# A change to a kernel

A Trainium2 kernel in raw Bass. Each change is traced through the code before it is run; then its result is given, and at the end why.

## The inputs

From the reference program:

~~~python
D_MODEL = 1024
BATCH = 1
SEQ = 256
DEPTH = 2
DEC_BATCH = 8
DEC_SEQ = 1
PAST_LEN = 1024
PAGE_SIZE = 128
N_A_LAYERS = DEPTH // 2
N_B_LAYERS = DEPTH - N_A_LAYERS
CHUNK = 128
D_A = D_MODEL
A_GROUPS = 8
A_GROUP_DIM = D_A // A_GROUPS
N_HEADS = 8
HEAD_DIM = D_MODEL // (2 * N_HEADS)
V_DIM = 2 * HEAD_DIM
ROT_DIM = HEAD_DIM // 4
ROPE_THETA = 500000.0
Q_BLOCK = 128
N_EXPERTS = 16
N_EXPERT_GROUPS = 4
EXPERTS_PER_GROUP = N_EXPERTS // N_EXPERT_GROUPS
TOP_K = 2
D_EXPERT = 512
DEEPNORM_ALPHA = (2 * DEPTH) ** 0.25
DEEPNORM_BETA = (8 * DEPTH) ** -0.25
LN_EPS = 1e-5
kernel_name = 'yoco_gmlp_diffattn_moe_step'
~~~

The reference program's inputs, by name, type and shape:

~~~text
x_prompt: float32 [1, 256, 1024]
x_sample: float32 [8, 1, 1024]
cache_k: float32 [80, 128, 8, 2, 64]
cache_v: float32 [80, 128, 8, 128]
page_table: int32 [8, 8]
c_prompt: float32 [1, 1024]
c_sample: float32 [8, 1024]
ada_w: float32 [2, 1024, 6144]
ada_b: float32 [2, 6144]
ln_g: float32 [2, 2, 1024]
ln_b: float32 [2, 2, 1024]
a_w_in: float32 [1, 1024, 2048]
a_ln_g: float32 [1, 1024]
a_ln_b: float32 [1, 1024]
a_w_s: float32 [1, 8, 128, 128]
a_b_s: float32 [1, 8, 128]
a_w_out: float32 [1, 1024, 1024]
kv_w_k: float32 [1024, 1024]
kv_w_v: float32 [1024, 1024]
b_w_q: float32 [1, 1024, 1024]
b_lam_q1: float32 [1, 64]
b_lam_k1: float32 [1, 64]
b_lam_q2: float32 [1, 64]
b_lam_k2: float32 [1, 64]
b_subln_g: float32 [1, 128]
b_w_o: float32 [1, 1024, 1024]
router_w: float32 [1024, 16]
router_bias: float32 [16]
moe_w_gate: float32 [2, 16, 1024, 512]
moe_w_up: float32 [2, 16, 1024, 512]
moe_w_down: float32 [2, 16, 512, 1024]
~~~

## The kernel

This version passes the check below. Parts that the changes do not touch are left out, as marked.

~~~python
import math
from contextlib import ExitStack, contextmanager
import numpy as np
import concourse.bass as bass
from concourse import mybir
F32 = mybir.dt.float32
I32 = mybir.dt.int32
ALU = mybir.AluOpType
ACT = mybir.ActivationFunctionType
AX = mybir.AxisListType
P = 128
D = 1024
C = D // P
TP = 256
NB = 8
T = TP + NB
DEPTH = 2
NE = 16
EG = 4
FE = 512
FB = FE // P
H = 8
HD = 64
# ... lines 24 to 27 left out
ROT = HD // 4
ALPHA = (2 * DEPTH) ** 0.25
EPS = 1e-5
LAM_INIT = 0.8 - 0.6 * math.exp(-0.3 * 1)
NEG = -1e30
# ... lines 33 to 41 stand in the diff
    k[:, K_ID:K_ID + P] = np.eye(P)
    half = ROT // 2
    for c in range(2):
        for i in range(half):
            a, b = c * HD + i, c * HD + half + i
# ... lines 47 to 64 stand in the diff
        self.sem, self.n, self.turn = sem, 0, None
    def add(self, k=1):
        self.n += k
        return self.value()
    def value(self, back=0):
        v = self.n - back
        return v if self.turn is None else self.turn + v
@contextmanager
def turns(eng, count, per):
    before = {t: t.n for t in per}
# ... lines 75 to 80 left out
        t.turn = None
        t.n = before[t] + k * count
def build(nc, a, o):
    with ExitStack() as ctx:
        def sb(name, shape, dt=F32):
            return ctx.enter_context(nc.sbuf_tensor(name, shape, dt))
        def sem(name):
            return ctx.enter_context(nc.semaphore(name))
        wring = sb("wring", [P, SLOTS, TILE])
        kst = sb("kst", [P, K_N])
# ... lines 91 to 99 stand in the diff
        wsT = sb("wsT", [P, 8, P])
        bsb = sb("bsb", [P, 8, P])
        ws00 = sb("ws00", [P, 8])
        rw = sb("rw", [P, C, NE])
# ... lines 104 to 112 stand in the diff
        lgT = sb("lgT", [NE, T])
        lg = sb("lg", [P, 3, NE])
        score = sb("score", [P, 3, NE])
        sel = sb("sel", [P, 3, NE])
        top = [sb(f"top{i}", [P, 3, NE]) for i in range(2)]
# ... lines 118 to 133 stand in the diff
        mrow = mrows[0:NR, :].rearrange("p (b n) -> p b n", b=2)
        psc = mrows[:, :].rearrange("p (j c s) -> p j c s", j=2, c=2)
# ... lines 136 to 139 left out
        smx = lamx[:, 2:4, :].rearrange("p a d -> p (a d)")
        wnew = lamx[:, 2, :].rearrange("p (b h) -> p b h", b=NB)
# ... lines 142 to 149 stand in the diff
        sS, sE = tokB[:, 0, :], tokB[:, 1, :]
        ksm = ws[:, :, :].rearrange("p g n -> p (g n)")
        osb = bsb[:, :, :].rearrange("p g n -> p (g n)")
        qtok = wsT[:, :, :].rearrange("p g n -> p (g n)")
        pj = [ctx.enter_context(nc.psum_tensor(f"pj{i}", [P, 512], F32)) for i in range(NBANK)]
        tb = [ctx.enter_context(nc.psum_tensor(f"tb{i}", [P, 512], F32)) for i in range(2)]
        st = [ctx.enter_context(nc.psum_tensor(f"st{i}", [P, T], F32)) for i in range(2)]
# ... lines 157 to 159 left out
        stored = {n: sem(f"{n}_stored") for n in ("cv", "kp", "ks", "vp", "vs", "yp", "ys")}
        pool_own = sem("pool_own")
        ws_masked = sem("ws_masked")
        c_silu = sem("c_silu")
        pj_done, pj_evac = sem("pj_done"), sem("pj_evac")
        tb_done, tb_evac = sem("tb_done"), sem("tb_evac")
        st_done = sem("st_done")
        dve_own = sem("dve_own")
        op_ready = sem("op_ready")
        act_in = sem("act_in")
# ... lines 170 to 176 stand in the diff
        @block.tensor
        def _(pe):
            g, b, sd = Tally(pj_done), Tally(tb_done), Tally(st_done)
            op, an, sqn = Tally(op_ready), Tally(a_ready), Tally(sq_ready)
            loads = [0] * SLOTS
            banks = [0]
            def loaded(s, k=1, turn=0):
                loads[s] += 16 * k
                pe.wait_ge(slot_in[s], turn + loads[s])
            def operand():
                pe.wait_ge(op_ready, op.add())
            def squares():
                pe.wait_ge(sq_ready, sqn.add())
            def group(rows, n, pairs):
# ... lines 191 to 199 left out
            def small(parts):
                if b.n >= 2:
                    pe.wait_ge(tb_evac, b.value(1))
                bank = tb[b.n % 2]
                for (rows, c0, n), fn in parts:
                    m = fn(bank[0:rows, c0:c0 + n])
                m.then_inc(tb_done, 1)
                b.add()
            def emptied():
                pe.wait_ge(tb_evac, b.value())
            def tr(src, rows=P):
                return lambda dst: pe.transpose(dst, src, ident[0:rows, 0:rows])
            def mm(lhsT, rhs, start=True, stop=True):
                return lambda dst: pe.matmul(dst, lhsT, rhs, start=start, stop=stop)
            def project(s, src, turn=0):
                loaded(s, turn=turn)
                w = wring[:, s, :].rearrange("p (k n) -> p k n", n=512)
                for f in range(4):
# ... lines 218 to 224 stand in the diff
            def norm(src):
                stat(src, 0)
                squares()
                stat(sqT, 1)
            def to_tokens(src):
                for q in range(2):
                    small([((NB, c * P, P), tr(src[:, 4 * q + c, TP:T])) for c in range(4)])
                for j in range(2):
                    for q in range(2):
                        small([((P, c * P, P), tr(src[:, 4 * q + c, j * P:(j + 1) * P])) for c in range(4)])
# ... lines 235 to 281 left out
            def moe(l):
                operand()
# ... lines 284 to 316 stand in the diff
            operand()
            for s in (0, 1, 3, 4):
# ... lines 319 to 407 left out
        def _(sp):
# ... lines 409 to 412 left out
            def load(s, src, groups, n=512):
                if free[s]:
                    sp.wait_ge(*free[s])
                sp.dma_start(slot(s, n), src).then_inc(slot_in[s], 16)
                done[0] += groups
                free[s] = (pj_done, done[0])
# ... lines 419 to 428 left out
            sp.dma_start(vrow[V_SUB:V_SUB + 1, :], a["b_subln_g"]).then_inc(rows_in, 16)
            sp.dma_start(arow, a["ada_b"].rearrange("l (c p) -> (l c) p", p=P)).then_inc(rows_in, 16)
            sp.dma_start(tokB[:], a["x_prompt"][0].rearrange("(j p) d -> p j d", p=P)).then_inc(x_in, 16)
            sp.dma_start(tokA[0:NB, 2, :], a["x_sample"].rearrange("b t d -> (b t) d")).then_inc(x_in, 16)
            for n in range(12):
                load(n % SLOTS, columns("ada_w", n, 0), 1)
            for n in range(4):
# ... lines 436 to 471 stand in the diff
            for s, n in ((3, 0), (4, 1)):
                load(s, columns("kv_w_v", n), 4)
# ... lines 474 to 503 left out
            for n in range(2):
                sp.wait_ge(pj_done, spread + 3 * (7 + n))
                sp.dma_start(slot(4 + n), columns("b_w_o", n, 0)).then_inc(slot_in[4 + n], 16)
            values = at["values"]
# ... lines 508 to 510 left out
                        pages(vals, t * 2 + (2 + seq), k, 2 * seq + k, pj_done, t * 4 + (values + 2 * (seq + 1)))
            free[0] = free[1] = (pj_done, values + 14)
# ... lines 513 to 519 stand in the diff
            sp.dma_start(o["y_sample"].rearrange("b t d -> (b t) d"), tokA[0:NB, 2, :]).then_inc(stored["ys"], 16)
            for n in stored:
                sp.wait_ge(stored[n], 16)
        @block.gpsimd
        def _(pool):
            pool.dma_start(ptab[:], a["page_table"].rearrange("(o b) n -> o (b n)", o=1)).then_inc(table_in, 16)
            pool.dma_start(ws[:], a["a_w_s"][0].rearrange("g i j -> i g j")).then_inc(small_in, 16)
            pool.dma_start(bsb[:], a["a_b_s"].to_broadcast([P, 8, P])).then_inc(small_in, 16)
# ... lines 528 to 530 left out
            pool.dma_start(rbias[:], a["router_bias"].rearrange("(o e) -> o e", o=1).to_broadcast([P, NE])).then_inc(small_in, 16)
# ... lines 532 to 560 stand in the diff
            sd = Tally(st_done)
            def square(src):
                act.wait_ge(act_in, inp.add())
                act.activation(sqT[:], src, ACT.Square).then_inc(sq_ready, 1)
# ... lines 565 to 571 stand in the diff
                evac(mrow[:, n % 2, :], rows=NR, n=512)
            act.wait_ge(rows_in, 16 * 8)
            act.activation(crow, crow, ACT.Silu).then_inc(c_silu, 1)
# ... lines 575 to 578 left out
            act.wait_ge(pool_own, 1)
            norm(zT)
            for f in range(C):
                evac(yT[:, f, :])
# ... lines 583 to 615 stand in the diff
                evac(abT[:, f, :])
# ... lines 617 to 621 left out
            for s in range(NB):
# ... lines 623 to 632 stand in the diff
                    act.wait_ge(act_in, inp.add())
                    act.activation(pex[:, j, 0, 0:n], psc[:, j, 0, 0:n], ACT.Exp, bias=pst[:, j, 0:1],
                                   accum_out=pst[:, j, 2:3]).then_inc(act_out, 1)
                    act.activation(pex[:, j, 1, 0:n], psc[:, j, 1, 0:n], ACT.Exp, bias=pst[:, j, 1:2],
                                   accum_out=pst[:, j, 3:4]).then_inc(act_out, 1)
                if h:
                    act.wait_ge(tb_done, at[f"rows{h - 1}"])
# ... lines 640 to 643 left out
            act.activation(yT[:], yT[:], ACT.Sqrt).then_inc(act_out, 1)
# ... lines 645 to 649 left out
            assert g.n == at["end"]
# ... lines 651 to 657 stand in the diff
                dve.wait_ge(dve_own, own.add())
            def last_empty():
                dve.wait_ge(tb_evac, tbe.value())
            def batch():
                dve.wait_ge(tb_done, tbe.value() + 1)
                return tb[tbe.n % 2]
            def empty(ins):
                ins.then_inc(tb_evac, 1)
                tbe.add()
            def ready(ins):
                ins.then_inc(op_ready, 1)
                dve.wait_ge(op_ready, op.add())
            def ask(ins):
                ins.then_inc(act_in, 1)
                inp.add()
            def answered(n=1):
                dve.wait_ge(act_out, out.add(n))
            def mod_rows(l, n):
                bank = batch()[:, 0:64].rearrange("p (c r) -> p c r", r=16)[:, :, 0:NR]
                plus = 1.0 if (n // 2) % 3 else 0.0
                bias = adabT[:, 48 * l + 4 * n:48 * l + 4 * n + 4].unsqueeze(2).to_broadcast([P, 4, NR])
# ... lines 679 to 685 left out
            def residual(gate, groups):
                link(dve.tensor_scalar(xT[:], xT[:], ALPHA, None, ALU.mult))
                if groups:
                    dve.wait_ge(pj_evac, groups)
                for c in range(C):
                    dve.scalar_tensor_tensor(yT[:, c, 0:TP], yT[:, c, 0:TP], mT[:, gate + c, 0:1], xT[:, c, 0:TP],
                                             ALU.mult, ALU.add)
                link(dve.tensor_tensor(yT[:, :, TP:T], yT[:, :, TP:T], mT[:, gate:gate + C, 1:NR], ALU.mult))
                ready(dve.tensor_tensor(yT[:, :, TP:T], yT[:, :, TP:T], xT[:, :, TP:T], ALU.add))
            def across(x):
# ... lines 696 to 702 stand in the diff
                link(dve.tensor_tensor(src, src, across(rs[:]), ALU.mult))
# ... lines 704 to 707 left out
            def tokens(sample, prompt):
                for q in range(2):
                    empty(dve.tensor_copy(sample[0:NB, q * 512:(q + 1) * 512], batch()[0:NB, :]))
# ... lines 711 to 716 stand in the diff
            empty(dve.tensor_copy(adabT[:], bank[:, P:P + 96]))
# ... lines 718 to 744 left out
            def reduce(dst, src, op):
                link(dve.tensor_reduce(dst, src, AX.X, op))
            def first_max(dst, src, keys, shape):
                reduce(one[:], src, ALU.max)
                link(dve.tensor_tensor(dst, src, one[:].to_broadcast(shape), ALU.is_equal))
                link(dve.tensor_tensor(dst, dst, keys, ALU.mult))
# ... lines 751 to 756 stand in the diff
                bank = batch()[:, 0:3 * NE].rearrange("p (j e) -> p j e", e=NE)
# ... lines 758 to 760 left out
                full = [P, 3, NE]
# ... lines 762 to 781 left out
                keys = kidx[:].unsqueeze(1).to_broadcast(full)
# ... lines 783 to 832 stand in the diff
                last_empty()
# ... lines 834 to 838 left out
            for q in range(2):
# ... lines 840 to 846 stand in the diff
            ask(dve.tensor_reduce(lams[0:1, 0:2].unsqueeze(2), lv[:, :, 0, :], AX.X, ALU.add))
# ... lines 848 to 875 left out
            m3 = smx.rearrange("p (b x) -> p b x", b=NB)
# ... lines 877 to 903 stand in the diff
                    bank = batch()
# ... lines 905 to 945 left out
def kernel(**inputs):
    import concourse.bacc as bacc
    from concourse.bass_utils import run_bass_kernel_spmd
# ... lines 949 to 954 stand in the diff
    build(nc, ins, outs)
    r = run_bass_kernel_spmd(nc, [arrays], core_ids=[0])
    return tuple(r.results[0][f"out_{n}"] for n, _ in _OUTS)
~~~

## The check

Each version is built for the chip and then run in the instruction-level simulator with its race detector on. The run must end, and the outputs must be finite and agree with the reference within bounds. A version can fail by a data race, a semaphore race, a deadlock, NaN or inf, wrong values, a read of memory that it has not written, or a refusal by the build. The simulator fills memory that was never written with NaN and refuses most reads of bytes that still belong to an earlier tile. The race detector takes semaphore waits and drains, with what follows from them, as order. Queue order serves between TensorE's matmuls and transposes, except in the row-tile case below; on another engine it does not order a compute instruction's write after an earlier compute instruction's read, whatever the distance. It also counts as data races, when nothing orders them, two engines on one PSUM bank and 32-partition quadrant, reads included; two matmuls from different row tiles of one tiling mode into one bank and quadrant; and two Pool instructions in which different Q7 cores both read or both write the same 16 partitions, the cores being counted from each operand's start partition. A wait on an engine's compute instruction covers its earlier compute instructions. Most reads of SBUF or PSUM bytes last written under another tensor's name are refused, padding included.

## Change 1, to the kernel above

~~~diff
--- before.py
+++ after.py
@@ -33,9 +33,15 @@
 SLOTS = 6
 TILE = 4096
 NBANK = 4
+TOP = 2
+SLOT_N = TOP * T
+SPAN = P
+PACK = SLOT_N + SPAN
+NK = -(-SLOT_N // P)
+LAST = SLOT_N - (NK - 1) * P
 NR = 1 + NB
-K_ID, K_ROT, K_ONE, K_MEAN, K_MASK, K_COS, K_SIN = 0, 128, 256, 384, 512, 768, 768 + T
-K_N = 768 + 2 * T
+K_ID, K_ROT, K_ONE, K_TRI, K_MASK, K_IOTA, K_PART = 0, 128, 256, 384, 512, 768, 768 + T
+K_N = 768 + T + 5
 V_LNG, V_LNB, V_AG, V_AB, V_SUB, V_N = 0, 32, 64, 72, 80, 81
 def constants():
     k = np.zeros((P, K_N), np.float32)
@@ -47,18 +53,24 @@
             k[b, K_ROT + a] = -1.0
             k[a, K_ROT + b] = 1.0
     k[:, K_ONE:K_ONE + P] = 1.0
-    k[:, K_MEAN:K_MEAN + P] = 1.0 / D
+    k[:, K_TRI:K_TRI + P] = np.arange(P)[:, None] < np.arange(P)[None, :]
+    k[:, K_IOTA:K_IOTA + T] = np.arange(T)
     k[:, K_MASK + P:K_MASK + 2 * P] = np.where(
         np.arange(P)[:, None] >= np.arange(P)[None, :], 0.0, NEG)
+    k[:, K_PART:K_PART + 5] = np.arange(P)[:, None] + P * np.arange(5)[None, :]
+    return k
+def rotary():
+    k = np.zeros((P, 2, T), np.float32)
+    half = ROT // 2
     inv = 1.0 / (np.float32(500000.0) ** (np.arange(0, ROT, 2, dtype=np.float32) / ROT))
     pos = np.concatenate([np.arange(TP), np.full(NB, PAST)]).astype(np.float32)
     ang = (pos[None, :] * inv.astype(np.float32)[:, None]).astype(np.float32)
-    k[:, K_COS:K_COS + T] = 1.0
+    k[:, 0] = 1.0
     for c in range(2):
         for r in range(2):
             a = c * HD + r * half
-            k[a:a + half, K_COS:K_COS + T] = np.cos(ang)
-            k[a:a + half, K_SIN:K_SIN + T] = np.sin(ang)
+            k[a:a + half, 0] = np.cos(ang)
+            k[a:a + half, 1] = np.sin(ang)
     return k
 class Tally:
     def __init__(self, sem):
@@ -91,9 +103,8 @@
         xT = sb("xT", [P, C, T])
         hT = sb("hT", [P, C, T])
         yT = sb("yT", [P, C, T])
-        sqT = sb("sqT", [P, C, T])
-        abT = sb("abT", [P, 2 * C, T])
-        cqT = sb("cqT", [P, C, T])
+        reg1 = sb("reg1", [P, C * PACK])
+        reg2 = sb("reg2", [P, C * PACK])
         tokA = sb("tokA", [P, 3, D])
         tokB = sb("tokB", [P, 2, D])
         ws = sb("ws", [P, 8, P])
@@ -104,9 +115,7 @@
         rbias = sb("rbias", [P, NE])
         vT = sb("vecT", [P, V_N])
         adabT = sb("adabT", [P, 96])
-        crows = sb("crows", [P, D])
         cT = sb("cT", [P, C, NR])
-        mrows = sb("mrows", [P, D])
         mT = sb("mT", [P, 48, NR])
         rs = sb("rs", [P, T])
         epsc = sb("epsc", [P, 1])
@@ -118,16 +127,40 @@
         key = sb("key", [P, 3, NE])
         pair = [sb(f"pair{i}", [P, 3, EG]) for i in range(4)]
         one = sb("one", [P, 3, 1])
+        stack = sb("stack", [P, 3, 4, NE])
+        sg = sb("sg", [P, 3, 6])
+        ncol = sb("ncol", [NE, 1])
+        pos = sb("pos", [P, 3, NE])
+        nrow = sb("nrow", [P, 2 * NE])
+        lim = sb("lim", [P, 2, NE])
+        starts = sb("starts", [1, 3 * NE + 1], I32)
+        startf = sb("startf", [1, 3 * NE + 1])
         kidx = sb("kidx", [P, NE])
-        kint = sb("kint", [P, NE], I32)
         ptab = sb("ptab", [1, NB * NPG], I32)
         lamx = sb("lamx", [P, 4, HD])
         lams = sb("lams", [1, 5])
         nlam = sb("nlam", [P, 1])
         subg = sb("subg", [P, 1])
         pst = sb("pst", [P, 2, 6])
-        snew = sb("snew", [P, NB, 16])
         scol = sb("scol", [P, 1])
+        abT = reg1[:, 0:2 * C * T].rearrange("p (c t) -> p c t", t=T)
+        crows = reg1[:, 2 * C * T:C * PACK]
+        cqT = reg2[:, 0:C * T].rearrange("p (c t) -> p c t", t=T)
+        sqT = reg2[:, C * T:2 * C * T].rearrange("p (c t) -> p c t", t=T)
+        mrows = reg2[:, 2 * C * T:C * PACK]
+        xg = reg1[:, :].rearrange("p (c n) -> p c n", n=PACK)
+        yg = reg2[:, :].rearrange("p (c n) -> p c n", n=PACK)
+        yr = reg1[:, 0:NK * D].rearrange("p (k n) -> p k n", n=D)
+        pick = yT[:, :, :].rearrange("p c t -> p (c t)")[:, 0:3 * SLOT_N].rearrange("p (j n) -> p j n", n=SLOT_N)
+        put = hT[:, :, :].rearrange("p c t -> p (c t)")[:, 0:NK * T].rearrange("p (k t) -> p k t", t=T)
+        piece = hT[:, :, :].rearrange("p c t -> p (c t)")[:, 0:2048].rearrange("p (b k n) -> p b k n", b=2, n=P)
+        flatB = tokB[:, :, :].rearrange("p b n -> p (b n)")
+        aT = flatB[:, 0:1024].rearrange("p (b f n) -> p b f n", b=2, n=P)
+        upT = flatB[:, 1024:1536].rearrange("p (f n) -> p f n", n=P)
+        sgB = flatB[:, 0:4 * T].rearrange("p (i t) -> p i t", t=T)
+        xe = tokA[:, 0:2, :].rearrange("p b (c n) -> p b c n", n=P)
+        cos, sin = flatB[:, 0:T], flatB[:, T:2 * T]
+        snew = stack[:, :, :, :].rearrange("p j i e -> p (j i) e")[:, 0:NB, :]
         vrow = tokA[0:V_N, 0, 0:P]
         arow = tokA[0:96, 0, P:2 * P]
         crow = crows[0:NR, :]
@@ -142,8 +175,6 @@
         srow = lamv[0:1, 0:2, :].rearrange("o a d -> o (a d)")
         uT = abT[:, 0:C, :]
         zT = abT[:, C:2 * C, :]
-        aT = cqT[:, :, :].rearrange("p (b f) t -> p b f t", b=2)
-        upT = tokB[:, :, :].rearrange("p b n -> p (b n)")[:, 0:FB * T].rearrange("p (f t) -> p f t", f=FB)
         ident = kst[:, K_ID:K_ID + P]
         qbc = yT[:, :, :].rearrange("p c t -> p (c t)")[:, 0:2 * D].rearrange("p (b n) -> p b n", b=2)
         prod = sqT[:, :, :].rearrange("p c t -> p (c t)")[:, 0:2 * D]
@@ -170,7 +201,11 @@
         act_out = sem("act_out")
         sq_ready = sem("sq_ready")
         a_ready = sem("a_ready")
-        acc_done = sem("acc_done")
+        xe_ready = sem("xe_ready")
+        yg_clear = sem("yg_clear")
+        rotary_in = sem("rotary_in")
+        routed = sem("routed")
+        more = [{n: sem(f"more{l}_{n}") for n in ("x", "piece", "done", "silu", "evac", "mask")} for l in range(DEPTH)]
         keys_used = sem("keys_used")
         at = {}
         block = ctx.enter_context(nc.Block())
@@ -218,7 +253,7 @@
                     group(P, T, [(w[:, k, f * P:(f + 1) * P], src[:, k, :]) for k in range(C)])
             def stat(src, which):
                 for k in range(C):
-                    m = pe.matmul(st[which][:, :], kst[:, K_MEAN:K_MEAN + P], src[:, k, :],
+                    m = pe.matmul(st[which][:, :], kst[:, K_ONE:K_ONE + P], src[:, k, :],
                                   start=(k == 0), stop=(k == C - 1))
                 m.then_inc(st_done, 1)
                 sd.add()
@@ -284,33 +319,105 @@
                 small([((NE, 0, T), mm(rw[:, k, :], hT[:, k, :], k == 0, k == C - 1)) for k in range(C)])
                 emptied()
                 small([((n, NE * j, NE), tr(lgT[:, j * P:j * P + n], NE)) for j, n in enumerate((P, P, NB))])
+                at[f"router{l}"] = b.n
+                to_tokens(hT)
                 operand()
-                small([((NE, P * j, n), tr(lg[0:n, j, :], n)) for j, n in enumerate((P, P, NB))])
+                tiles = (P, P, NB)
+                small([((NE, 0, 1), mm(key[0:n, j, :], kst[0:n, K_ONE:K_ONE + 1], j == 0, j == 2))
+                       for j, n in enumerate(tiles)])
                 emptied()
-                for e in range(NE):
-                    small([((P, 0, T), mm(ident[0:NE, e:e + 1].to_broadcast([NE, P]), lgT[:]))])
+                count = ncol[:, 0:1].to_broadcast([NE, P])
+                below = kst[0:NE, K_TRI:K_TRI + NE]
+                parts = []
+                for j, n in enumerate(tiles):
+                    at_j = (n, NE * j, NE)
+                    parts.append((at_j, mm(ncol[:, 0:1].to_broadcast([NE, n]), below, True, False)))
+                    for i in range(j):
+                        parts.append((at_j, mm(kst[:, K_ONE:K_ONE + n], key[:, i, :], False, False)))
+                    parts.append((at_j, mm(kst[0:n, K_TRI:K_TRI + n], key[0:n, j, :], False, True)))
+                parts.append(((P, 3 * NE, NE), mm(count, ident[0:NE, 0:NE])))
+                parts.append(((P, 4 * NE, NE), mm(count, below)))
+                small(parts)
+                operand()
+                for c in range(C):
+                    for half in range(2):
+                        group(P, T, [(tokA[0:n, j, c * P:(c + 1) * P], pick[0:n, j, half * T:(half + 1) * T])
+                                     for j, n in enumerate(tiles)])
                 at[f"moe{l}"] = g.n
+                xn = Tally(xe_ready)
+                xn.n = NE * l
+                def block4(s, n, blocks, src):
+                    w = wring[:, s, :].rearrange("p (k n) -> p k n", n=n)
+                    bank = pj[banks[0] % NBANK]
+                    banks[0] += 1
+                    pe.wait_ge(pj_evac, g.value(NBANK - 1))
+                    for i, f in enumerate(blocks):
+                        for k in range(4096 // n):
+                            m = pe.matmul(bank[:, i * P:(i + 1) * P], w[:, k, f * P:(f + 1) * P], src[:, k, :],
+                                          start=(k == 0), stop=(k == 4096 // n - 1))
+                    m.then_inc(pj_done, 1)
+                    g.add()
                 def step(s3, up, par, turn=0):
                     if up:
-                        project(s3, hT, turn)
-                        project(s3 + 1, hT, turn)
+                        pe.wait_ge(xe_ready, xn.add())
+                        for s in (s3, s3 + 1):
+                            loaded(s, turn=turn)
+                            block4(s, 512, range(FB), xe[:, int(s3 > 0), :, :])
                     if par is not None:
                         loaded(s3 + 2, turn=turn)
                         pe.wait_ge(a_ready, an.add())
-                        w = wring[:, s3 + 2, :].rearrange("p (k n) -> p k n", n=D)
-                        for d in range(C):
-                            group(P, T, [(w[:, k, d * P:(d + 1) * P], aT[:, par, k, :]) for k in range(FB)])
+                        for d in range(2):
+                            block4(s3 + 2, D, range(4 * d, 4 * d + 4), aT[:, par, :, :])
                 step(0, True, None)
                 step(3, True, 0)
                 step(0, True, 1)
-                with turns(pe, 6, {g: 32, an: 2}) as i:
+                with turns(pe, 6, {g: 8, an: 2, xn: 2}) as i:
                     step(3, True, 0, i * 16)
                     step(0, True, 1, i * 16)
                 for s in range(SLOTS):
                     loads[s] += 16 * 5
                 step(3, True, 0)
                 step(0, False, 1)
+                pe.wait_ge(pj_evac, g.n)
+                at[f"moe{l}_main"] = g.n
+                more_pe(l)
+                small([((6, P * j, n), tr(sg[0:n, j, :], n)) for j, n in enumerate(tiles)])
+                emptied()
+                for i in range(4):
+                    small([((P, 0, T), mm(ident[0:4, i:i + 1].to_broadcast([4, P]), lgT[0:4, :]))])
+                for k in range(NK):
+                    n = P if k < NK - 1 else LAST
+                    for q in range(2):
+                        small([((n, c * P, P), tr(yg[:, 4 * q + c, k * P:k * P + n])) for c in range(4)])
+                operand()
+                for c in range(C):
+                    group(P, T, [(yr[0:(P if k < NK - 1 else LAST), k, c * P:(c + 1) * P], put[0:(P if k < NK - 1 else LAST), k, :])
+                                 for k in range(NK)])
                 at[f"moe{l}_end"] = g.n
+            def more_pe(l):
+                m = more[l]
+                pe.wait_ge(routed, l + 1)
+                many = pe.value_load(starts[0:1, 3 * NE:3 * NE + 1], min_val=0, max_val=1)
+                with pe.If(many):
+                    x, p_, ev = Tally(m["x"]), Tally(m["piece"]), Tally(m["evac"])
+                    with turns(pe, NE, {x: 2, p_: 32 * 24, ev: 24}):
+                        for half in range(2):
+                            pe.wait_ge(m["x"], x.add())
+                            for rnd in range(12):
+                                pe.wait_ge(m["piece"], p_.add(32))
+                                if rnd < 4:
+                                    for b_ in range(2):
+                                        for k in range(C):
+                                            i = pe.matmul(pj[b_][:, 0:P], piece[:, b_, k, :], xe[:, 0, k, :],
+                                                          start=(k == 0), stop=(k == C - 1))
+                                else:
+                                    for k in range(FB):
+                                        i = pe.matmul(pj[0][:, 0:P], piece[:, k // 2, k % 2, :], aT[:, 0, k, :],
+                                                      start=(k == 0), stop=(k == FB - 1))
+                                i.then_inc(m["done"], 1)
+                                pe.wait_ge(m["evac"], ev.add())
+                with pe.Else():
+                    pe.nop()
             moe(0)
             operand()
             norm(yT)
@@ -436,36 +543,61 @@
                 load(n, columns("a_w_in", n, 0), 4)
             for n in range(2):
                 load(4 + n, columns("a_w_out", n, 0), 4)
+            def more_sp(l):
+                m = more[l]
+                sp.wait_ge(routed, l + 1)
+                many = sp.value_load(starts[0:1, 3 * NE:3 * NE + 1], min_val=0, max_val=1)
+                with sp.If(many):
+                    sp.wait_ge(pj_evac, at[f"moe{l}_main"])
+                    done = Tally(m["evac"])
+                    w = [a[n][l].rearrange("e (k p) n -> e p k n", p=P) for n in ("moe_w_gate", "moe_w_up", "moe_w_down")]
+                    with turns(sp, NE, {done: 24}) as e:
+                        for half in range(2):
+                            for rnd in range(12):
+                                for b_ in range(2):
+                                    if rnd < 4:
+                                        src = w[b_][bass.ds(e, 1), :, :, rnd * P:(rnd + 1) * P]
+                                        dst = piece[:, b_, :, :]
+                                    else:
+                                        src = w[2][bass.ds(e, 1), :, 2 * b_:2 * b_ + 2, (rnd - 4) * P:(rnd - 3) * P]
+                                        dst = piece[:, b_, 0:2, :]
+                                    sp.dma_start(dst, src.rearrange("a p k n -> p (a k) n")).then_inc(m["piece"], 16)
+                                sp.wait_ge(m["evac"], done.add())
+                with sp.Else():
+                    sp.nop()
             def moe_loads(l):
                 gate = a["moe_w_gate"][l].rearrange("e (k p) n -> e p k n", p=P)
                 up = a["moe_w_up"][l].rearrange("e (k p) n -> e p k n", p=P)
                 down = a["moe_w_down"][l].rearrange("e (k p) n -> e p k n", p=P)
                 def step(s, e):
                     if e < NE:
-                        load(s, gate[e], 4)
-                        load(s + 1, up[e], 4)
+                        load(s, gate[e], 1)
+                        load(s + 1, up[e], 1)
                     if e > 0:
-                        load(s + 2, down[e - 1], 8, D)
+                        load(s + 2, down[e - 1], 2, D)
+                done[0] = at[f"moe{l}"]
                 step(0, 0)
                 step(3, 1)
                 step(0, 2)
-                first = at[f"moe{l}"] + 8
+                first = at[f"moe{l}"] + 2
                 with sp.Fori(0, 6) as i:
                     for k in range(2):
                         s = 3 - 3 * k
                         e = i * 2 + (3 + k)
-                        for slot_, src, n, used in ((s, gate[bass.ds(e, 1)], 512, 4), (s + 1, up[bass.ds(e, 1)], 512, 8),
-                                                    (s + 2, down[bass.ds(e - 1, 1)], D, 16)):
-                            sp.wait_ge(pj_done, i * 32 + (first + 16 * k + used))
+                        for slot_, src, n, used in ((s, gate[bass.ds(e, 1)], 512, 1), (s + 1, up[bass.ds(e, 1)], 512, 2),
+                                                    (s + 2, down[bass.ds(e - 1, 1)], D, 4)):
+                            sp.wait_ge(pj_done, i * 8 + (first + 4 * k + used))
                             sp.dma_start(slot(slot_, n), src.rearrange("a p k n -> p (a k) n")).then_inc(slot_in[slot_], 16)
-                last = first + 16 * 13
-                done[0] = last + 16
+                last = first + 4 * 13
+                done[0] = last + 4
                 for k, s in ((-1, 3), (0, 0)):
-                    for j, used in enumerate((4, 8, 16)):
-                        free[s + j] = (pj_done, last + 16 * k + used)
+                    for j, used in enumerate((1, 2, 4)):
+                        free[s + j] = (pj_done, last + 4 * k + used)
                 step(3, 15)
                 step(0, 16)
-                assert done[0] == at[f"moe{l}_end"]
+                assert done[0] == at[f"moe{l}_main"]
+                more_sp(l)
+                done[0] = at[f"moe{l}_end"]
             moe_loads(0)
             for s, n in ((0, 0), (1, 1)):
                 load(s, columns("kv_w_k", n), 4)
@@ -513,7 +645,6 @@
             free[2] = free[3] = (pj_done, values + 16)
             free[4] = (pj_done, values + 20)
             free[5] = (pj_done, values + 24)
-            done[0] = values + 24
             moe_loads(1)
             sp.wait_ge(tb_evac, at["y_tok"])
             sp.dma_start(o["y_prompt"][0].rearrange("(j p) d -> p j d", p=P), tokA[:, 0:2, :]).then_inc(stored["yp"], 16)
@@ -532,29 +663,37 @@
             for n, name in enumerate(("b_lam_q1", "b_lam_k1", "b_lam_q2", "b_lam_k2")):
                 pool.dma_start(lamv[:, n, :], a[name]).then_inc(small_in, 16)
             pool.memset(epsc[:], EPS).then_inc(pool_own, 1)
-            pool.iota(kint[:], pattern=[[-1, NE]], base=NE, channel_multiplier=0).then_inc(pool_own, 1)
+            kint = stack[:, 0, 0, :].bitcast(I32)
+            pool.iota(kint, pattern=[[-1, NE]], base=NE, channel_multiplier=0).then_inc(pool_own, 1)
             pool.wait_ge(pool_own, 2)
-            pool.tensor_copy(kidx[:], kint[:]).then_inc(pool_own, 1)
+            pool.tensor_copy(kidx[:], kint).then_inc(pool_own, 1)
             pool.wait_ge(small_in, 16 * 9)
             pool.affine_select(out=ws[:], in_=ws[:], compare_op=ALU.is_ge, fill=0.0, base=0,
                                pattern=[[0, 8], [-1, P]], channel_multiplier=1).then_inc(ws_masked, 1)
             pool.wait_ge(tb_evac, at["v_tok"])
             pool.dma_start(o["chunk_v_sample"].rearrange("l b t d -> (l b t) d"), tokA[0:NB, 2, :]).then_inc(stored["cv"], 16)
+            def clear(l):
+                pool.wait_ge(tb_evac, at[f"router{l}"])
+                pool.memset(reg2[:], 0.0).then_inc(yg_clear, 1)
+            clear(0)
+            pool.wait_ge(tb_evac, at["turn1_0"])
+            pool.dma_start(flatB[:, 0:2 * T], a["rotary"].rearrange("p a t -> p (a t)")).then_inc(rotary_in, 16)
             pool.wait_ge(tb_evac, at["k_tok"])
             pool.dma_start(o["k_prompt"][0].rearrange("(j p) h c d -> p j (h c d)", p=P), tokB[:]).then_inc(stored["kp"], 16)
             pool.dma_start(o["k_sample"].rearrange("b t h c d -> (b t) (h c d)"), ksm[0:NB, :]).then_inc(stored["ks"], 16)
             pool.wait_ge(tb_evac, at["v2_tok"])
             pool.dma_start(o["v_prompt"][0].rearrange("(j p) h e -> p j (h e)", p=P), tokA[:, 0:2, :]).then_inc(stored["vp"], 16)
             pool.dma_start(o["v_sample"].rearrange("b t h e -> (b t) (h e)"), tokA[0:NB, 2, :]).then_inc(stored["vs"], 16)
+            clear(1)
         @block.scalar
         def _(act):
-            g, inp, an, acc = Tally(pj_evac), Tally(act_in), Tally(a_ready), Tally(acc_done)
+            g, inp, an = Tally(pj_evac), Tally(act_in), Tally(a_ready)
             banks = [0]
             def evac(dst, func=ACT.Copy, rows=P, n=T):
                 bank = pj[banks[0] % NBANK]
                 banks[0] += 1
                 act.wait_ge(pj_done, g.add())
-                act.activation(dst, bank[0:rows, 0:n], func).then_inc(pj_evac, 1)
+                act.activation(dst, bank[0:rows, 0:n] if n < 512 or rows < P else bank[:, :].rearrange("p (f n) -> p f n", n=P), func).then_inc(pj_evac, 1)
             def answer(dst, src, func, **kw):
                 act.wait_ge(act_in, inp.add())
                 act.activation(dst, src, func, **kw).then_inc(act_out, 1)
@@ -565,7 +704,7 @@
             def norm(src):
                 square(src)
                 act.wait_ge(st_done, sd.add(2))
-                act.activation(rs[:], st[1][:, :], ACT.Sqrt, bias=epsc[:, 0:1]).then_inc(act_out, 1)
+                act.activation(rs[:], st[1][:, :], ACT.Sqrt, bias=epsc[:, 0:1], scale=1.0 / D).then_inc(act_out, 1)
             def rows(l, n):
                 if n >= 2:
                     act.wait_ge(tb_done, at[f"turn{l}_{n - 2}"])
@@ -583,33 +722,48 @@
             norm(yT[:])
             def moe(l):
                 answer(score[:], lg[:], ACT.Exp)
+                for c in range(C):
+                    for half in range(2):
+                        evac(xg[:, c, half * T:(half + 1) * T])
+                act.wait_ge(routed, l + 1)
+                act.wait_ge(yg_clear, l + 1)
                 def up(par, wait):
-                    for f in range(FB):
-                        evac(aT[:, par, f, :], ACT.Silu)
+                    evac(aT[:, par, :, :], ACT.Silu, n=512)
                     if wait:
                         act.wait_ge(a_ready, an.add())
-                    for f in range(FB):
-                        evac(upT[:, f, :])
-                def down(wait):
-                    if wait:
-                        act.wait_ge(acc_done, acc.add())
-                    for d in range(C):
-                        evac(sqT[:, d, :])
+                    evac(upT, n=512)
+                def down(e):
+                    first = act.value_load(starts[0:1, bass.ds(e, 1)], min_val=0, max_val=SLOT_N)
+                    for d in range(2):
+                        evac(yg[:, 4 * d:4 * d + 4, bass.ds(first, P)], n=512)
                 up(0, False)
                 up(1, True)
-                down(False)
+                down(0)
                 up(0, True)
-                down(True)
-                with turns(act, 6, {g: 32, an: 2, acc: 2}):
+                down(1)
+                with turns(act, 6, {g: 8, an: 2}) as i:
                     up(1, True)
-                    down(True)
+                    down(i * 2 + 2)
                     up(0, True)
-                    down(True)
+                    down(i * 2 + 3)
                 up(1, True)
-                down(True)
-                down(True)
+                down(14)
+                down(15)
                 an.add()
-                acc.add()
+                m = more[l]
+                many = act.value_load(starts[0:1, 3 * NE:3 * NE + 1], min_val=0, max_val=1)
+                with act.If(many):
+                    done = Tally(m["done"])
+                    with turns(act, NE, {done: 24}):
+                        for half in range(2):
+                            for rnd in range(4):
+                                act.wait_ge(m["done"], done.add())
+                                act.activation(aT[:, 0, rnd, :], pj[0][:, 0:P], ACT.Silu).then_inc(m["silu"], 1)
+                            done.add(8)
+                with act.Else():
+                    act.nop()
+                for c in range(C):
+                    evac(yT[:, c, :])
             moe(0)
             norm(yT[:])
             for f in range(2 * C):
@@ -623,10 +777,10 @@
                 if s >= 2:
                     act.wait_ge(keys_used, 2 * (s - 1))
                 for n in range(2):
-                    evac(qbc[:, s % 2, n * 512:(n + 1) * 512], n=512)
+                    evac(qbc[:, s % 2, n * 512:(n + 1) * 512].rearrange("p (f n) -> p f n", n=P), n=512)
                 rows(1, 4 + s)
             answer(sE, sE, ACT.Exp)
-            answer(snew[:], snew[:], ACT.Exp)
+            answer(snew, snew, ACT.Exp)
             for h in range(H):
                 for j in range(2):
                     n = (j + 1) * P
@@ -651,7 +805,7 @@
         @block.vector
         def _(dve):
             own, tbe, op, inp, out = Tally(dve_own), Tally(tb_evac), Tally(op_ready), Tally(act_in), Tally(act_out)
-            an, acc, gp = Tally(a_ready), Tally(acc_done), Tally(pj_evac)
+            an, gp = Tally(a_ready), Tally(pj_evac)
             sd = Tally(st_done)
             def link(ins):
                 ins.then_inc(dve_own, 1)
@@ -696,7 +850,7 @@
                 return x.unsqueeze(1).to_broadcast([P, C, T])
             def norm(src, dst, g0, b0):
                 dve.wait_ge(st_done, sd.add())
-                ask(dve.tensor_tensor(src, src, across(st[0][:, :]), ALU.subtract))
+                ask(dve.scalar_tensor_tensor(src, across(st[0][:, :]), -1.0 / D, src, ALU.mult, ALU.add))
                 sd.add()
                 answered()
                 link(dve.reciprocal(rs[:], rs[:]))
@@ -711,6 +865,7 @@
                 for j in range(2):
                     for q in range(2):
                         empty(dve.tensor_copy(prompt[:, j, q * 512:(q + 1) * 512], batch()[:, :]))
+            dve.memset(pos[:], 0.0)
             link(dve.memset(lg[:], 0.0))
             bank = batch()
             link(dve.tensor_copy(vT[:], bank[:, 0:V_N]))
@@ -751,6 +906,33 @@
                 reduce(one[:], dst, ALU.max)
                 link(dve.tensor_tensor(dst, dst, one[:].to_broadcast(shape), ALU.is_equal))
             dve.wait_ge(pool_own, 3)
+            def more_dve(l):
+                m = more[l]
+                many = dve.value_load(starts[0:1, 3 * NE:3 * NE + 1], min_val=0, max_val=1)
+                with dve.If(many):
+                    done, silu, ev, x, ms = (Tally(m[n]) for n in ("done", "silu", "evac", "x", "mask"))
+                    with turns(dve, NE, {done: 24, silu: 8, ev: 24, x: 2, ms: 18}) as e:
+                        for half in range(2):
+                            first = dve.value_load(starts[0:1, bass.ds(e + NE * (half + 1), 1)], min_val=0, max_val=SLOT_N)
+                            dve.tensor_scalar(upT[:, 0, :], kst[:, K_IOTA:K_IOTA + P], lim[:, half, bass.ds(e, 1)], None,
+                                              ALU.is_lt).then_inc(m["mask"], 1)
+                            dve.wait_ge(m["mask"], ms.add())
+                            dve.tensor_copy(xe[:, 0, :, :], xg[:, :, bass.ds(first, P)]).then_inc(m["x"], 1)
+                            x.add()
+                            for rnd in range(12):
+                                dve.wait_ge(m["done"], done.add())
+                                if rnd < 4:
+                                    dve.wait_ge(m["silu"], silu.add())
+                                    i = dve.tensor_tensor(aT[:, 0, rnd, :], aT[:, 0, rnd, :], pj[1][:, 0:P], ALU.mult)
+                                else:
+                                    dve.tensor_tensor(upT[:, 1, :], pj[0][:, 0:P], upT[:, 0, :], ALU.mult).then_inc(m["mask"], 1)
+                                    dve.wait_ge(m["mask"], ms.add())
+                                    row = yg[:, rnd - 4:rnd - 3, bass.ds(first, P)]
+                                    i = dve.tensor_tensor(row, row, upT[:, 1:2, :], ALU.add)
+                                i.then_inc(m["evac"], 1)
+                                dve.wait_ge(m["evac"], ev.add())
+                with dve.Else():
+                    dve.nop()
             def moe(l):
                 modulate(24, 32)
                 empty(dve.tensor_copy(lgT[:], batch()[0:NE, 0:T]))
@@ -783,50 +965,97 @@
                 first_max(top[0][:], sel[:], keys, full)
                 link(dve.scalar_tensor_tensor(sel[:], top[0][:], 2 * NEG, sel[:], ALU.mult, ALU.add))
                 first_max(top[1][:], sel[:], keys, full)
-                link(dve.tensor_tensor(top[0][:], top[0][:], top[1][:], ALU.add))
-                link(dve.tensor_tensor(score[:], score[:], top[0][:], ALU.mult))
+                ready(dve.tensor_tensor(key[:], top[0][:], top[1][:], ALU.add))
+                for n in (("cv",), ("vp", "vs"))[l]:
+                    dve.wait_ge(stored[n], 16)
+                tokens(tokA[:, 2, :], tokA)
+                empty(dve.tensor_copy(ncol[:], batch()[0:NE, 0:1]))
+                link(dve.tensor_tensor(score[:], score[:], key[:], ALU.mult))
                 reduce(one[:], score[:], ALU.add)
                 link(dve.reciprocal(one[:], one[:]))
-                ready(dve.tensor_tensor(lg[:], score[:], one[:].to_broadcast(full), ALU.mult))
-                empty(dve.tensor_copy(lgT[:], batch()[0:NE, 0:T]))
-                for e in range(NE):
-                    empty(dve.tensor_copy(abT[:, e, :], batch()[:, 0:T]))
+                link(dve.tensor_tensor(score[:], score[:], one[:].to_broadcast(full), ALU.mult))
+                bank = batch()
+                dve.tensor_copy(pos[:, 0:2, :], bank[:, 0:2 * NE].rearrange("p (j e) -> p j e", e=NE))
+                dve.tensor_copy(pos[0:NB, 2, :], bank[0:NB, 2 * NE:3 * NE])
+                empty(dve.tensor_copy(nrow[:], bank[:, 3 * NE:5 * NE]))
                 last_empty()
-                link(dve.memset(yT[:], 0.0))
+                for i in range(2):
+                    dve.tensor_tensor(stack[:, :, i, :], top[i][:], pos[:], ALU.mult)
+                    link(dve.tensor_tensor(stack[:, :, 2 + i, :], top[i][:], score[:], ALU.mult))
+                reduce(sg[:, :, 0:4].unsqueeze(3), stack[:], ALU.add)
+                link(dve.tensor_scalar(sg[:, :, 4:6], sg[:, :, 0:2], -float(T), None, ALU.add))
+                for j in range(3):
+                    for half in range(2):
+                        at_h = pick[:, j, half * T:(half + 1) * T]
+                        s0 = 4 * half
+                        iota = kst[:, K_IOTA:K_IOTA + T]
+                        link(dve.tensor_scalar(at_h, iota, sg[:, j, s0:s0 + 1], None, ALU.is_equal))
+                        i = dve.scalar_tensor_tensor(at_h, iota, sg[:, j, s0 + 1:s0 + 2], at_h, ALU.is_equal, ALU.add)
+                ready(i)
+                dve.tensor_copy(startf[:, 0:NE], nrow[0:1, NE:2 * NE])
+                for k in range(2):
+                    dve.tensor_scalar(startf[:, NE * (k + 1):NE * (k + 2)], nrow[0:1, NE:2 * NE], float(SPAN * (k + 1)),
+                                      float(SLOT_N), ALU.add, ALU.min)
+                    dve.tensor_scalar(lim[:, k, :], nrow[:, 0:NE], -float(SPAN * (k + 1)), None, ALU.add)
+                reduce(startf[:, 3 * NE:3 * NE + 1], nrow[0:1, 0:NE], ALU.max)
+                link(dve.tensor_scalar(startf[:, 3 * NE:3 * NE + 1], startf[:, 3 * NE:3 * NE + 1], float(SPAN), None, ALU.is_gt))
+                dve.tensor_copy(starts[:], startf[:]).then_inc(routed, 1)
+                dve.wait_ge(routed, l + 1)
+                link(dve.memset(xg[:, :, SLOT_N:PACK], 0.0))
+                dve.wait_ge(pj_evac, at[f"moe{l}"])
                 gp.n = at[f"moe{l}"]
-                def gated(par, e):
-                    dve.wait_ge(pj_evac, gp.add(8))
-                    link(dve.tensor_tensor(aT[:, par, :, :], aT[:, par, :, :], upT, ALU.mult))
-                    dve.tensor_tensor(aT[:, par, :, :], aT[:, par, :, :], abT[:, bass.ds(e, 1), :].to_broadcast([P, FB, T]),
-                                      ALU.mult).then_inc(a_ready, 1)
+                xn = Tally(xe_ready)
+                xn.n = NE * l
+                def gather(par, e):
+                    first = dve.value_load(starts[0:1, bass.ds(e, 1)], min_val=0, max_val=SLOT_N)
+                    dve.tensor_copy(xe[:, par, :, :], xg[:, :, bass.ds(first, P)]).then_inc(xe_ready, 1)
+                    xn.add()
+                def gated(par, groups):
+                    dve.wait_ge(pj_evac, gp.add(groups))
+                    dve.tensor_tensor(aT[:, par, :, :], aT[:, par, :, :], upT, ALU.mult).then_inc(a_ready, 1)
                     an.add()
-                def added():
-                    dve.wait_ge(pj_evac, gp.add(8))
-                    dve.tensor_tensor(yT[:], yT[:], sqT[:], ALU.add).then_inc(acc_done, 1)
-                    dve.wait_ge(acc_done, acc.add())
-                gated(0, 0)
-                gated(1, 1)
-                added()
+                gather(0, 0)
+                gather(1, 1)
                 gated(0, 2)
-                added()
-                with turns(dve, 6, {gp: 32, own: 2, an: 2, acc: 2}) as i:
-                    gated(1, i * 2 + 3)
-                    added()
-                    gated(0, i * 2 + 4)
-                    added()
-                gated(1, 15)
-                added()
-                added()
-                residual(40, None)
+                gather(0, 2)
+                gated(1, 2)
+                gather(1, 3)
+                gated(0, 4)
+                gather(0, 4)
+                with turns(dve, 6, {gp: 8, an: 2, xn: 2}) as i:
+                    gated(1, 4)
+                    gather(1, i * 2 + 5)
+                    gated(0, 4)
+                    gather(0, i * 2 + 6)
+                gated(1, 4)
+                dve.wait_ge(pj_evac, gp.add(4))
+                assert gp.n == at[f"moe{l}_main"]
+                more_dve(l)
+                empty(dve.tensor_copy(lgT[0:6, :], batch()[0:6, 0:T]))
+                for i in range(4):
+                    empty(dve.tensor_copy(sgB[:, i, :], batch()[:, 0:T]))
+                for k in range(NK):
+                    n = P if k < NK - 1 else LAST
+                    for q in range(2):
+                        empty(dve.tensor_copy(yr[0:n, k, q * 512:(q + 1) * 512], batch()[0:n, :]))
+                last_empty()
+                for k in range(NK):
+                    mine = kst[:, K_PART + k:K_PART + k + 1]
+                    dve.scalar_tensor_tensor(put[:, k, :], sgB[:, 0, :], mine, sgB[:, 2, :], ALU.is_equal, ALU.mult)
+                    link(dve.scalar_tensor_tensor(rs[:], sgB[:, 1, :], mine, sgB[:, 3, :], ALU.is_equal, ALU.mult))
+                    i = dve.tensor_tensor(put[:, k, :], put[:, k, :], rs[:], ALU.add)
+                    if k < NK - 1:
+                        link(i)
+                ready(i)
+                residual(40, at[f"moe{l}_end"])
             moe(0)
             ready(norm(yT[:], xT, V_LNG + 8, V_LNB + 8))
             for n in range(4):
                 mod_rows(1, n)
             last_empty()
             modulate(0, 8)
-            cos = kst[:, K_COS:K_COS + T]
-            sin = kst[:, K_SIN:K_SIN + T]
-            for x in (uT, cqT[:]):
+            dve.wait_ge(rotary_in, 16)
+            for x in (uT, cqT):
                 for h in range(H):
                     turned = sqT[:, h, :]
                     empty(dve.tensor_tensor(turned, batch()[:, 0:T], sin, ALU.mult))
@@ -840,7 +1069,7 @@
                 empty(dve.tensor_scalar(qtok[0:NB, q * 512:(q + 1) * 512], batch()[0:NB, :], HD ** -0.5, None, ALU.mult))
             ready(dve.tensor_tensor(rs[:, 0:64].rearrange("p (h b) -> p h b", b=NB), cqT[:, :, TP:T], uT[:, :, TP:T], ALU.mult))
             for c in range(2):
-                empty(dve.tensor_scalar(snew[:].rearrange("p b (h c) -> p c h b", c=2)[:, c],
+                empty(dve.tensor_scalar(snew.rearrange("p b (h c) -> p c h b", c=2)[:, c],
                                         batch()[:, 0:64].rearrange("p (h b) -> p h b", b=NB), HD ** -0.5, None, ALU.mult))
             lv = lamv.rearrange("o (a b) d -> o a b d", b=2)
             link(dve.tensor_tensor(lv[:, :, 0, :], lv[:, :, 0, :], lv[:, :, 1, :], ALU.mult))
@@ -877,27 +1106,27 @@
             ready(dve.tensor_reduce(m3, by_page, AX.X, ALU.max))
             empty(dve.tensor_reduce(scol[:], batch()[:, 0:P], AX.X, ALU.max))
             empty(dve.tensor_copy(srow, batch()[0:1, 0:P]))
-            empty(dve.tensor_tensor(m3, batch()[:, 0:P].rearrange("p (b x) -> p b x", b=NB), snew[:], ALU.max))
+            empty(dve.tensor_tensor(m3, batch()[:, 0:P].rearrange("p (b x) -> p b x", b=NB), snew, ALU.max))
             last_empty()
             e4 = sE.rearrange("p (b g x) -> p b g x", b=NB, g=NPG)
             wide = [P, NB, NPG, 16]
             ask(dve.tensor_tensor(e4, sS.rearrange("p (b g x) -> p b g x", b=NB, g=NPG),
                                   m3.unsqueeze(2).to_broadcast(wide), ALU.subtract))
-            ask(dve.tensor_tensor(snew[:], snew[:], m3, ALU.subtract))
+            ask(dve.tensor_tensor(snew, snew, m3, ALU.subtract))
             dve.wait_ge(act_in, inp.value())
             answered()
             ready(dve.tensor_reduce(m3, sE.rearrange("p (b g x) -> p b x g", b=NB, g=NPG), AX.X, ALU.add))
             answered()
-            empty(dve.tensor_tensor(m3, batch()[:, 0:P].rearrange("p (b x) -> p b x", b=NB), snew[:], ALU.add))
+            empty(dve.tensor_tensor(m3, batch()[:, 0:P].rearrange("p (b x) -> p b x", b=NB), snew, ALU.add))
             last_empty()
             link(dve.reciprocal(smx, smx))
             odd = smx.rearrange("p (x c) -> p x c", c=2)[:, :, 1:2]
             link(dve.tensor_scalar(odd, odd, nlam[:, 0:1], None, ALU.mult))
             dve.tensor_tensor(e4, e4, m3.unsqueeze(2).to_broadcast(wide), ALU.mult)
-            link(dve.tensor_tensor(snew[:], snew[:], m3, ALU.mult))
+            link(dve.tensor_tensor(snew, snew, m3, ALU.mult))
             e5 = sE.rearrange("p (b x c) -> p b x c", b=NB, c=2)
             dve.tensor_tensor(sW.rearrange("p b g h -> p b (g h)"), e5[:, :, :, 0], e5[:, :, :, 1], ALU.add)
-            n4 = snew[:].rearrange("p b (h c) -> p b h c", c=2)
+            n4 = snew.rearrange("p b (h c) -> p b h c", c=2)
             ready(dve.tensor_tensor(wnew, n4[:, :, :, 0], n4[:, :, :, 1], ALU.add))
             for h in range(H):
                 for c in range(2):
@@ -949,6 +1178,7 @@
     nc = bacc.Bacc("TRN2", target_bir_lowering=False, num_devices=1)
     arrays = {f"in_{n}": np.ascontiguousarray(v) for n, v in inputs.items()}
     arrays["in_consts"] = constants()
+    arrays["in_rotary"] = rotary()
     ins = {n[3:]: nc.dram_tensor(n, v.shape, mybir.dt.from_np(v.dtype), kind="ExternalInput").ap()
            for n, v in arrays.items()}
     outs = {n: nc.dram_tensor(f"out_{n}", s, F32, kind="ExternalOutput").ap() for n, s in _OUTS}
~~~

### Trace

1. The hunks, in order.
 - Constants: K_MEAN, K_COS and K_SIN leave `kst`; K_TRI, K_IOTA and K_PART enter. cos/sin move to a new DRAM input `in_rotary`.
 - Buffers: `reg1` and `reg2` replace abT, cqT, sqT, crows and mrows, and carry `xg`, `yg`, `yr`. Views in yT (`pick`), hT (`put`, `piece`), tokB (`aT`, `upT`, `sgB`, cos/sin) and tokA (`xe`). New small tensors; snew and kint become views of `stack`.
 - Semaphores: acc_done goes; xe_ready, yg_clear, rotary_in, routed and `more` come.
 - PE: `stat` uses ones. The MoE becomes sparse: slot counting, gather, `block4`, an overflow path, scatter.
 - SP: new pj_done counts and `more_sp`. Pool: `clear` and the rotary DMA.
 - ACT: four-block evacuations at a register offset. DVE: routing, `gather`, `gated`, `more_dve`, `put`.
 - snew views in the attention; `in_rotary` in the host code.

2. Space. Gone per partition: kst shrinks by 1036 B (1296 to 1037 columns), sqT+abT+cqT 33792, crows+mrows 8192, kint 64, snew 512. Added: reg1+reg2 = 2·8·656·4 = 41984; stack 768, sg 72, ncol 4, pos 192, nrow 128, lim 128, starts 196, startf 196. Net +72 B. The named tensors sum as: wring 98304, kst 4148, xT/hT/yT 25344, regions 41984, tokA+tokB 20480, ws/wsT/bsb 12288, the rest about 9.9 KB, about 212460 B in all. The Trainium skill's SBUF page puts the usable size at about 208 KiB, 212992 B. Rounding each tensor up to 32 B gives about 212832, still inside.

3. Norm. PE now sums with ones; DVE computes `st[0] * (-1.0 / D) + src`, and ACT's Sqrt has `scale=1.0 / D`. The mean and variance are the old ones, with one PSUM input on the DVE instruction.

4. Slot arithmetic. SLOT_N = 528, PACK = 656, NK = 5, LAST = 16. The largest start is 528 and 528+128 = 656, so `xg[:, :, bass.ds(first, P)]` stays inside. The tail 528..655 gets `memset(xg[:, :, SLOT_N:PACK], 0.0)` behind a link. No NaN comes from there.

5. tb batches. PE after the router: six from `to_tokens(hT)`, one count, `emptied()`, one for positions. DVE: `tokens` (6), `ncol`, then pos/nrow (1). They match, and tokA is guarded by `dve.wait_ge(stored[n], 16)`.

6. SP counts. With M = at["moe"], gate t is group M+2+4(t-1)+1 for t ≥ 1. Loading expert 3 (i=0, k=0) waits for first+1 = M+3, which is gate 1, the previous user of slot 3. At i=5, k=1, expert 14 waits for first+45, gate 12. `last` = M+54; the tail brings done to last+10 = M+64. PE issues 2+15·4+2 = 64 groups. The assertion holds.

7. pj banks. 16 gather groups, 64 main, 8 final; a loop trip has 8, a multiple of NBANK, so PE and ACT agree on the bank each trip. `block4` waits `g.value(NBANK - 1)`, which covers the bank's previous evacuation.

8. aT and upT. ACT rewrites upT for expert e+1 after `act.wait_ge(a_ready, an.add())`, that is after gated(e). It rewrites aT[par] after pj_done of gate e+2, which PE issues after down(e). Both are ordered.

9. yg spans overlap, so is down(e+1) ordered after down(e) on ACT? For an ordinary step the d=0 group is n+4 and PE waited for pj_evac ≥ n, which covers the earlier write. The last pair, down(14) and down(15), lies only two groups apart, so no such wait exists there. These are two writes on one ACT queue. The check names a write after a read, not this case, so it stays only possible.

10. xe_ready: how many increments does DVE give per layer, and how many does PE count? DVE's `gather` ends with `.then_inc(xe_ready, 1)`. Before the loop stand `gather(0, 0)`, `gather(1, 1)`, `gather(0, 2)`, `gather(1, 3)`, `gather(0, 4)`: 5. The loop runs six trips with `gather(1, i * 2 + 5)` and `gather(0, i * 2 + 6)`. Trip 0 gathers 5 and 6, trip 3 gathers 11 and 12, trip 5 gathers 15 and 16. That is 12 more, 17 in all, the last for an expert 16 that does not exist. It reads starts[16], a valid cell (at most 528), so it stays in bounds.

11. PE waits once per `up` step: 3 before the loop, 2·6 in it, 1 after: 16. Layer 0: expert e waits for e+1, which gather(e) supplies, since gathers run in expert order. The seventeenth increment is consumed by no one. The spare write goes to xe[:, 0] after gated(14), whose wait covers gate and up 14, the last readers of that half. Layer 0 is unharmed.

12. Layer 1. PE sets `xn.n = NE * l` = 16, so expert 0 waits for xe_ready ≥ 17. The semaphore already holds 17 from layer 0; no printed line clears it. Expert 0's wait passes with no gather done in layer 1. Expert 1 waits for 18, which DVE reaches with gather(0, 0), not gather(1, 1). Each wait is one gather short.

13. Does another wait order PE behind the gather? Between the wait and the matmul stand `loaded(s)` (weights, free to arrive early) and `pe.wait_ge(pj_evac, g.value(NBANK - 1))`, an ACT count. DVE's gather(0, 0) itself comes after `dve.wait_ge(pj_evac, at[f"moe{l}"])`, routing work and a memset, and ACT does not wait for gather. The preceding `operand()` is raised by `ready(i)` after pick, before the gather. So `block4(s, 512, range(FB), xe[:, 0, :, :])` reads tokA[:, 0, :] while DVE may still be about to write it. For expert 1, xe[:, 1] has the same gap.

14. Overflow path. Per expert SP sends 24·32 on piece, PE counts 32·24; mask 18, silu 8 and evac 24 agree. SP waits for evac before reusing `piece`. These counts close.

15. Rotary. The DMA into flatB follows tb_evac at turn1_0, which DVE reaches after its last sgB read; DVE waits `rotary_in` 16. Closed.

16. Weighing. The xe_ready miscount holds on every schedule: in layer 1 PE's read of xe is unordered against DVE's gather of the same tokA bytes. Increments come only from DVE's queue, in order, so the semaphore itself is not ambiguous; the wait is merely too low. The yg overlap in step 9 comes earlier but is only possible, and is also a data race. The forecast is a data race on xe in the second MoE layer, with wrong values behind it.

Verdict before the run: it fails with a data race (chance of passing: 4 in 100).

### Result

The version failed with a data race.

~~~text
RaceCondition: Single-core race (core 0)
WRITE(reg2) without proper synchronization with prior op WRITE(reg2) which is Activation instruction #119, but this WRITE is only synchronized with Activation instructions through #118.
Prior Instruction I-6010 : ACT Activation out=[dt.float32@reg2_set:R[Activation_tmp_6008][[5248, 128], [656, 4], [1, 128]]] in=[dt.float32@pj0_set:[[512, 128], [1, 512]], 0, 1, 0] func=ActivationFunctionType.Copy  update:S[pj_evac]++1
Current Instruction I-6033 : ACT Activation out=[dt.float32@reg2_set:R[Activation_tmp_6031][[5248, 128], [656, 4], [1, 128]]] in=[dt.float32@pj2_set:[[512, 128], [1, 512]], 0, 1, 0] func=ActivationFunctionType.Copy  update:S[pj_evac]++1
~~~

## Trying a fix

Step 9 found this: #119 (I-6010, pj0) is down(14)'s first evacuation, I-6033 (pj2) down(15)'s; order reaches only #118. ACT must wait for its pj_evac total between them. Steps 10 to 12's xe_ready slip is mended too: 17 per layer.

~~~diff
--- before.py
+++ after.py
@@ -346,5 +346,5 @@
                 at[f"moe{l}"] = g.n
                 xn = Tally(xe_ready)
-                xn.n = NE * l
+                xn.n = (NE + 1) * l
                 def block4(s, n, blocks, src):
                     w = wring[:, s, :].rearrange("p (k n) -> p k n", n=n)
@@ -749,4 +749,5 @@
                 up(1, True)
                 down(14)
+                act.wait_ge(pj_evac, g.value())
                 down(15)
                 an.add()
@@ -1006,5 +1007,5 @@
                 gp.n = at[f"moe{l}"]
                 xn = Tally(xe_ready)
-                xn.n = NE * l
+                xn.n = (NE + 1) * l
                 def gather(par, e):
                     first = dve.value_load(starts[0:1, bass.ds(e, 1)], min_val=0, max_val=SLOT_N)
~~~

After down(14), g.value() equals every pj_evac increment ACT has issued, so the wait ends and orders both halves of down(15) behind it. No count or space changes. In layer 1, expert 0 now waits for 18 on xe_ready, which gather(0, 0) supplies, and expert 15 for 33 of 34, so neither can hang. The remaining risk is a further race after the first MoE layer, in the scatter or the reused regions. Chance of passing: 76 in 100.

The patched version passed the check.

The pass confirms that the added wait orders the writes of `down(14)` and `down(15)`; the patched version was not run on a chip. The try's "No count or space changes" holds for `pj_evac` and for space; the values that PE waits for on `xe_ready` in layer 1 rise by one. DVE's copy of that tally feeds no wait, so only PE's hunk moves a threshold. No run tested the `xe_ready` hunks alone, so they are not proven; by the count they fit. The spare gather for expert 16 remains, and dropping it is the other place to mend.

## Why change 1 failed

The check decides this: waits and drains give order, and among compute instructions queue order serves only TensorE's matmuls and transposes, so two overlapping ACT writes need a wait or an explicit drain between them. The former kernel's `down` wrote `sqT` behind an `acc_done` wait, which the change removed.

For the chip, the Trainium skill's ScalarE page says that back-to-back ACTIVATEs overlap, and its PSUM page that the queue is strict FIFO. A strict FIFO gives the order in which the two start; whether the second write could land before the first was not tried on a chip, so harm there is not shown.

The trace in hindsight. The forecast was right, but by the wrong leading cause: the run stopped on the `yg` pair, while step 16 led with `xe_ready`. Step 9 found the pair and its distance.

False in step 9: "The check names a write after a read, not this case, so it stays only possible"; the check exempts only TensorE from needing a wait or drain. False likewise in step 16: "comes earlier but is only possible".

The second fault, 17 increments against 16 waits, recounts correctly, but no message reported it and it was not run alone. The patched version keeps the 17 gathers and starts layer 1's count at 17 instead. Steps 2 and 15 rest partly on left-out lines. The result settles step 9's doubt.

To carry over. When two instructions of one engine other than TensorE write overlapping bytes, look for a semaphore wait or a drain that orders the second after the first, directly or through another engine's waits. Look above all in the tail after a software-pipelined loop, where the distance that gave the order can shrink.
